# A change to a kernel

A Trainium2 kernel in raw Bass for eight cores. Each change is traced through the code before it is run; then its result is given, and at the end why.

## The inputs

From the reference program:

~~~python
D_MODEL = 1024
BATCH = 8
SEQ = 4096
DEPTH = 1
CTX_LEN = 256
GRID_W = 64
D_RNN = 1024
N_LRU_BLOCKS = 16
LRU_BLOCK = D_RNN // N_LRU_BLOCKS
CONV_W = 4
LRU_C = 8.0
N_HEADS = 16
HEAD_DIM = 64
D_NA = N_HEADS * HEAD_DIM
WIN_R = 8
WIN_C = 16
QBLK_C = 16
KBLK_C = 32
ROPE_BASE = 10000.0
N_EXPERTS = 16
D_EXPERT = 2048
EC_CAPACITY = 2
IN_SIZES = (D_RNN, D_RNN, D_NA, D_NA, D_NA, D_MODEL, D_MODEL)
N_IN = sum(IN_SIZES)
EPS = 1e-6
NEG_INF = -1e30
def setup_inputs(seed: int = 0) -> dict:
    key = jax.random.key(seed)
    ks = jax.random.split(key, 24)
    f32 = jnp.float32
    def nrm(k, shape, fan_in):
        return jax.random.normal(k, shape, f32) * (fan_in ** -0.5)
    def small(k, shape):
        return 0.02 * jax.random.normal(k, shape, f32)
    u = jax.random.uniform(ks[14], (DEPTH, 2, D_RNN), f32, minval=0.9, maxval=0.999)
    p = u ** (1.0 / LRU_C)
    lam = jnp.log(p) - jnp.log1p(-p)
    return {
        'x': jax.random.normal(ks[0], (BATCH, SEQ, D_MODEL), f32),
        'c': jax.random.normal(ks[1], (BATCH, D_MODEL), f32),
        'ctx': jax.random.normal(ks[2], (BATCH, CTX_LEN, D_MODEL), f32),
        'c_ctx': jax.random.normal(ks[3], (D_MODEL,), f32),
        'w_mod': nrm(ks[4], (DEPTH, D_MODEL, 6 * D_MODEL), D_MODEL),
        'b_mod': small(ks[5], (DEPTH, 6 * D_MODEL)),
        'w_in': nrm(ks[6], (DEPTH, D_MODEL, N_IN), D_MODEL),
        'b_in': small(ks[7], (DEPTH, N_IN)),
        'conv_w': nrm(ks[8], (DEPTH, CONV_W, D_RNN), CONV_W),
        'conv_b': small(ks[9], (DEPTH, D_RNN)),
        'lru_wa': nrm(ks[10], (DEPTH, 2, N_LRU_BLOCKS, LRU_BLOCK, LRU_BLOCK), LRU_BLOCK),
        'lru_ba': small(ks[11], (DEPTH, 2, D_RNN)),
        'lru_wi': nrm(ks[12], (DEPTH, 2, N_LRU_BLOCKS, LRU_BLOCK, LRU_BLOCK), LRU_BLOCK),
        'lru_bi': small(ks[13], (DEPTH, 2, D_RNN)),
        'lru_lambda': lam,
        'na_rpb': 0.1 * jax.random.normal(ks[15], (DEPTH, N_HEADS, 2 * WIN_R - 1, 2 * WIN_C - 1), f32),
        'w_proj_rnn': nrm(ks[16], (DEPTH, D_RNN, D_MODEL), D_RNN),
        'w_proj_na': nrm(ks[17], (DEPTH, D_NA, D_MODEL), D_NA),
        'w_out': nrm(ks[18], (DEPTH, D_MODEL, D_MODEL), D_MODEL),
        'w_router': nrm(ks[19], (DEPTH, D_MODEL, N_EXPERTS), D_MODEL),
        'w_exp_gate': nrm(ks[20], (DEPTH, N_EXPERTS, D_MODEL, D_EXPERT), D_MODEL),
        'w_exp_up': nrm(ks[21], (DEPTH, N_EXPERTS, D_MODEL, D_EXPERT), D_MODEL),
        'w_exp_down': nrm(ks[22], (DEPTH, N_EXPERTS, D_EXPERT, D_MODEL), D_EXPERT),
        'final_norm': 1.0 + small(ks[23], (D_MODEL,)),
    }
~~~

## The kernel

This version passes the check below. Parts that the changes do not touch are left out, as marked.

~~~python
import numpy as np
from contextlib import ExitStack
import concourse.bass as bass
import concourse.mybir as mybir
from concourse.bass_utils import run_bass_kernel_spmd
import ml_dtypes
F32 = mybir.dt.float32
BF16 = mybir.dt.bfloat16
I32 = mybir.dt.int32
U16 = mybir.dt.uint16
AF = mybir.ActivationFunctionType
ALU = mybir.AluOpType
D = 1024
NLAT = 4096
NCTX = 256
TE = NLAT + NCTX
# ... lines 17 to 25 left out
        self.off = SB_LO
    def sb(self, name, n, dtype=F32):
        size = {F32: 4, I32: 4, BF16: 2, U16: 2}[dtype]
        self.off = (self.off + 31) // 32 * 32
        t = self.nc.alloc_sbuf_tensor_at(name, [128, n], dtype, offset=self.off)
        self.off += n * size
        assert self.off <= SB_HI, (name, self.off)
        return t[:, :]
# ... lines 34 to 37 left out
    def wait_ge(self, sem, value):
        if value > self.seen.get(id(sem), 0):
            self.e.wait_ge(sem, value)
            self.seen[id(sem)] = value
def spans(n0, n1, step=512):
    return [(t, min(t + step, n1)) for t in range(n0, n1, step)]
def build_nc():
# ... lines 45 to 63 left out
    binv_d = din("bin_v", [128, D])
# ... lines 65 to 84 left out
    yrT_d = dscratch("yrT_s", [8, 128, 8, 512], BF16)
    ynT_d = dscratch("ynT_s", [8, 128, 8, 512], BF16)
    vall_d = dscratch("vall_s", [TE, 8 * 129], BF16)
    xn2_d = dscratch("xn2_s", [NLAT, D], BF16)
    modb_d = dscratch("modb_s", [128, 4096], F32)
    sg_d = dscratch("sg_s", [2, 8, 128, 8, 512], BF16)
    win_v = win_d.rearrange("(k p) n -> p k n", p=128)
    wmod_v = wmod_d.rearrange("(k p) j -> p k j", p=128)
    es = ExitStack()
    with es:
# ... lines 95 to 99 left out
        banks = [psum[:, 512 * i:512 * (i + 1)] for i in range(8)]
# ... lines 101 to 106 left out
        mem = Map(nc)
# ... lines 108 to 113 left out
        xnTv = xnT.rearrange("p (k t) -> p k t", k=8)
# ... lines 115 to 134 left out
        s_xin = ring("xin_in", 4)
# ... lines 136 to 148 left out
        def sp_prep(e, w):
# ... lines 150 to 155 left out
            for ti in range(34):
                src = ctx_d[ti * 128:(ti + 1) * 128, :] if ti < 2 else x_d[(ti - 2) * 128:(ti - 1) * 128, :]
# ... lines 158 to 234 left out
        def dve_prep(e, w):
# ... lines 236 to 254 left out
            for ti in range(34):
# ... lines 256 to 264 left out
                for k in (4, 5, 6, 7):
                    hb = 1
                    w.wait_ge(p_tr, 2 * ti + hb + 1)
                    e.tensor_scalar(out=xnTv[:, k, ti * 128:(ti + 1) * 128], in0=banks[2 * (ti % 3) + hb][:, (k % 4) * 128:(k % 4 + 1) * 128],
                                    scalar1=mpv[:, s_, 8 + k:9 + k], scalar2=mpv[:, s_, k:k + 1],
                                    op0=ALU.mult, op1=ALU.add).then_inc(d_ev, 1)
                if ti in MOD_AT:
# ... lines 272 to 274 left out
                    e.tensor_tensor(out=modrow[0:2, o:o + 512], in0=banks[7][0:2, :], in1=bmrow[0:2, o:o + 512], op=ALU.add).then_inc(d_mod, 1)
            for n in (4, 5):
                w.wait_ge(p_bc, n + 1)
                e.tensor_scalar(out=modb[:, n * 512:(n + 1) * 512], in0=banks[6 + n % 2][:, :], scalar1=1.0, scalar2=None,
                                op0=ALU.add).then_inc(d_bc, 1)
# ... lines 280 to 290 stand in the diff
        cb = mem.sb("cb", 8)
        lb = mem.sb("lb", 32)
        lam = mem.sb("lam", 16)
# ... lines 294 to 299 stand in the diff
        NSG = 4
        SGT = [mem.sb("SGT%d" % i, 1024, BF16) for i in range(NSG)]
# ... lines 302 to 310 left out
        p_lt, a_lt = sem("p_lru_tile"), sem("a_lru_tile")
        a_ex = sem("a_lru_exp")
        a_xcb = sem("a_xcb")
        d_cv, d_conv = sem("d_conv_step"), sem("d_conv")
        d_ix, d_ir, d_sc = sem("d_ixc"), sem("d_iroot"), sem("d_scan")
# ... lines 316 to 319 left out
        LT = {}
# ... lines 321 to 342 left out
        NB = 8
        def sum_chunk(t1):
            return max(t1 - NCTX - 1, 0) // 1024
        def sp_lru_consts(e, w):
            for (dst, src) in ((cw, convw_d), (cb, convb_d), (lb, lrub_d), (lam, lam_d), (binl, binpp_d)):
                e.dma_start(out=dst, in_=src).then_inc(s_lc, 16)
        def sp_lru(e, w):
            for i in range(64):
                u, t = divmod(2 * i, 8)
# ... lines 352 to 357 stand in the diff
            wlv = wl.rearrange("p (k n) -> p k n", k=8)
            if j:
                w.wait_ge(p_lt, LT["g", j - 1, 7] + 1)
            e.dma_start(out=wlv[:, :, 0:128], in_=win_v[:, :, j * 128:(j + 1) * 128]).then_inc(s_wl[j % 2], 16)
            e.dma_start(out=wlv[:, :, 128:256], in_=win_v[:, :, D + j * 128:D + (j + 1) * 128]).then_inc(s_wl[j % 2], 16)
        def load_wg4(e, w, j):
            w4v = wg4[j % 2].rearrange("p (g m) -> p g m", g=4)
            if j >= 2:
                w.wait_ge(p_lt, LT["z", j - 2, 1, 0, 8] + 1)
# ... lines 367 to 369 left out
        def load_wgc(e, w, u):
            if u >= 2:
                w.wait_ge(p_lt, LT["m", 8 * u - 9] + 1)
            e.dma_start(out=wgc[u % 2].rearrange("p (k n) -> p k n", k=8),
                        in_=win_v[:, :, 5 * D + u * 128:5 * D + (u + 1) * 128]).then_inc(s_wgc[u % 2], 16)
# ... lines 375 to 379 left out
        def pool_lru(e, w):
            load_wl(e, w, 1)
            for j in range(8):
                if j < 7:
                    load_wg4(e, w, j + 1)
                    load_wgc(e, w, 2 * j + 2)
# ... lines 386 to 391 stand in the diff
                    e.tensor_tensor(out=IB[1][:, c0:c1], in0=IB[0][:, c0:c1], in1=IB[1][:, c0:c1], op=ALU.add).then_inc(q_h, 1)
                w.wait_ge(d_yb, 4 * (j + 1))
                e.dma_start(out=yrT_d[:, :, j, :].rearrange("t p c -> p t c"),
                            in_=GY[j % 2].rearrange("p (t c) -> p t c", t=8)).then_inc(s_yr, 16)
            w.wait_ge(s_yr, 128)
        def pe_lru(e, w):
            def in_proj(j):
                wlv = wl.rearrange("p (k n) -> p k n", k=8)
                w.wait_ge(s_wl[j % 2], 32 * (j // 2 + 1))
                for kind, c0, tiles in (("x", 128, ETILES), ("g", 0, LTILES)):
                    for t, (t0, t1) in enumerate(tiles):
                        g = LT[kind, j, t]
                        w.wait_ge(a_lt, g - NB + 1)
# ... lines 405 to 418 left out
            def gates(j, d_, a_):
# ... lines 420 to 422 left out
                for t, (t0, t1) in enumerate(ETILES):
                    g = LT["z", j, d_, a_, t]
                    w.wait_ge(a_lt, g - NB + 1)
                    e.matmul(banks[g % NB][:, 0:t1 - t0], lhsT=w4v[:, d_ * 2 + a_, :], rhs=XCB[:, t0:t1],
                             start=True, stop=True).then_inc(p_lt, 1)
# ... lines 428 to 436 left out
            for j in range(8):
                if j < 7:
                    in_proj(j + 1)
# ... lines 440 to 445 stand in the diff
            w.wait_ge(a_lc, 1)
            e.activation(out=cneg, in_=cneg, func=AF.Ln, bias=epsc[:, 1:2], scale=1.0).then_inc(a_lc, 1)
            def in_proj(j):
                w.wait_ge(d_conv, j)
                for t, (t0, t1) in enumerate(ETILES):
                    g = LT["x", j, t]
                    w.wait_ge(p_lt, g + 1)
                    e.activation(out=XIN[:, t0:t1], in_=banks[g % NB][:, 0:t1 - t0], func=AF.Identity,
                                 bias=binl[:, 8 + j:9 + j], scale=1.0).then_inc(a_lt, 1)
                w.wait_ge(s_yr, 16 * (j - 1))
                for t, (t0, t1) in enumerate(LTILES):
                    g = LT["g", j, t]
                    w.wait_ge(p_lt, g + 1)
                    e.activation(out=GY[j % 2][:, t0 - NCTX:t1 - NCTX], in_=banks[g % NB][:, 0:t1 - t0],
                                 func=AF.Gelu_apprx_tanh, bias=binl[:, j:j + 1], scale=1.0).then_inc(a_lt, 1)
# ... lines 461 to 512 left out
        def dve_lru(e, w):
# ... lines 514 to 545 left out
            def scan(j, d_):
# ... lines 547 to 549 left out
                w.wait_ge(d_ix, 2 * (j + 1))
                e.tensor_tensor(out=Ib, in0=Ib, in1=XR, op=ALU.mult).then_inc(d_ir, 1)
                w.wait_ge(d_ir, n + 1)
                if d_ == 0:
                    e.tensor_tensor_scan(out=Ib, data0=AA, data1=Ib, initial=0.0, op0=ALU.mult, op1=ALU.add).then_inc(d_sc, 1)
                else:
                    e.tensor_tensor_scan(out=Ib[:, 0:NCTX][:, ::-1], data0=AA[:, 0:NCTX][:, ::-1], data1=Ib[:, 0:NCTX][:, ::-1],
                                         initial=0.0, op0=ALU.mult, op1=ALU.add).then_inc(d_cv, 1)
                    steps[0] += 1
                    w.wait_ge(d_cv, steps[0])
                    e.tensor_tensor_scan(out=Ib[:, NCTX:TE][:, ::-1], data0=AA[:, NCTX:TE][:, ::-1],
                                         data1=Ib[:, NCTX:TE][:, ::-1], initial=Ib[:, 0:1],
                                         op0=ALU.mult, op1=ALU.add).then_inc(d_sc, 1)
            conv(0)
            for j in range(8):
                ixc(j)
# ... lines 566 to 611 stand in the diff
        Wr = mem.sb("Wr", 8 * D, BF16)
        Wn = mem.sb("Wn", 8 * D, BF16)
        Wo = mem.sb("Wo", 8 * D, BF16)
        modb3 = mem.sb("modb3", 4096)
        wrt = mem.sb("wrt", 128)
        assert mem.off <= m_xnT
# ... lines 618 to 624 left out
        s_wq = ring("wq_in", 2)
        s_wv, s_bv, s_rpf = sem("wv_in"), sem("bv_in"), sem("rpf_in")
        s_cs = ring("cs_in", 2)
        q_one = sem("q_vones")
        q_z = sem("q_ebzero")
        p_qk, a_qk, p_rp = sem("p_qk"), sem("a_qk"), sem("p_rot")
        q_t1, d_t2, q_rope = sem("q_cos"), sem("d_sin"), sem("q_rope")
        a_rp = sem("a_bias")
        p_vp, d_vp = sem("p_v"), sem("d_v")
        s_vst = ring("v_out", 4)
        s_v = ring("v_in", 4)
        s_vc = ring("vc_in", 2)
# ... lines 637 to 682 left out
        for G in range(NU + 4):
# ... lines 684 to 690 left out
        for G in range(NU + 12):
            if rot_at(G) is not None:
                MISC.append(("r", rot_at(G)))
            if ytr_at(G) is not None:
                MISC.append(("y", ytr_at(G)))
        MISC_N = {job: i for i, job in enumerate(MISC)}
        def misc_free(w, job):
            i = MISC_N[job]
            if i:
                kind, n = MISC[i - 1]
                if kind == "r":
# ... lines 702 to 707 stand in the diff
            return (0, 1, 1, 2)[cb]
        def qk_tile(X):
            hp, i = divmod(X, 17)
            if i == 0:
                return hp, 1, 0, NCTX
            c, which = divmod(i - 1, 2)
            return hp, which, NCTX + 512 * c, NCTX + 512 * (c + 1)
        def sp_na(e, w):
            e.dma_start(out=binn, in_=binpp_d).then_inc(s_nc, 16)
            e.dma_start(out=rperm, in_=rperm_d).then_inc(s_nc, 16)
            def load_cs(k):
                c = k % 8
                w.wait_ge(d_t2, 2 * (k - 1))
                w.wait_ge(q_t1, 2 * (k - 1))
                e.dma_start(out=CS[k % 2][:, 0:512], in_=cos_d[:, c * 512:(c + 1) * 512]).then_inc(s_cs[k % 2], 16)
                e.dma_start(out=CS[k % 2][:, 512:1024], in_=sin_d[:, c * 512:(c + 1) * 512]).then_inc(s_cs[k % 2], 16)
            def load_rpf(i):
                w.wait_ge(a_rp, i)
                e.dma_start(out=rpf, in_=rpbg_d[i // 3, :, i % 3 * 576:(i % 3 + 1) * 576]).then_inc(s_rpf, 16)
            def load_vc(hp):
                w.wait_ge(p_pv, 32 * (hp - 1))
                e.dma_start(out=VC[hp % 2].rearrange("p (t c) -> p t c", t=2),
                            in_=vall_d[0:NCTX, hp * 129:(hp + 1) * 129].rearrange("(t p) c -> p t c", p=128)).then_inc(s_vc[hp % 2], 16)
            def load_v(q):
                hp, cb = divmod(q, 4)
                w.wait_ge(p_pv, 8 * (q - NVQ + 1))
                w.wait_ge(s_v[q % 4], 64 * (q // 4))
                src = vall_d[NCTX:TE, hp * 129:(hp + 1) * 129].rearrange("(g b k) c -> b k g c", b=4, k=64)
                for b in range(4):
                    e.dma_start(out=VT[q % NVQ][b * 32:(b + 1) * 32, :].rearrange("p (g c) -> p g c", g=16),
                                in_=src[b, kcol0(cb):kcol0(cb) + 32, :, :]).then_inc(s_v[q % 4], 16)
# ... lines 739 to 764 stand in the diff
                load_cs(k)
            load_rpf(6)
            for hp in range(8):
                for u in range(48):
                    G = 48 * hp + u
                    if u == 5 and hp:
                        w.wait_ge(d_yn, 8 * hp)
                        e.dma_start(out=ynT_d[:, :, hp - 1, :].rearrange("t p c -> p t c"),
                                    in_=YN.rearrange("p (t c) -> p t c", t=8)).then_inc(s_yn, 16)
# ... lines 774 to 779 left out
                    if u % 8 == 2 and 6 * hp + u // 8 + 7 < 48:
                        load_rpf(6 * hp + u // 8 + 7)
                    if G == 48 * 7 + 8:
                        w.wait_ge(p_qk, 136)
# ... lines 784 to 786 left out
            e.dma_start(out=ynT_d[:, :, 7, :].rearrange("t p c -> p t c"),
# ... lines 788 to 803 stand in the diff
                w.wait_ge(s_cs[k % 2], 32 * (k // 2 + 1))
                w.wait_ge(q_rope, n - 1)
                e.tensor_tensor(out=T1[n % 2], in0=QF[n % 2], in1=CS[k % 2][:, 0:512], op=ALU.mult).then_inc(q_t1, 1)
            def add(n):
                hp, i = divmod(n, 16)
                c, which = divmod(i, 2)
# ... lines 810 to 812 left out
                if which == 0:
                    e.tensor_tensor(out=QR[hp % 2][:, 512 * c:512 * (c + 1)], in0=T1[n % 2], in1=T2[n % 2], op=ALU.add).then_inc(q_rope, 1)
                else:
# ... lines 816 to 818 left out
                    for cb in range(4):
                        k0 = kcol0(cb)
                        ins = e.tensor_tensor(out=kv[:, cb, :, :], in0=t1[:, :, k0:k0 + 32], in1=t2[:, :, k0:k0 + 32], op=ALU.add)
                    ins.then_inc(q_rope, 1)
            for n in range(16):
                cos(n)
# ... lines 825 to 837 stand in the diff
                    add(rot_done_at(G))
            w.wait_ge(p_qk, 136)
            for i, (dstv, src) in enumerate(((Wrv, wpr_d), (Wnv, wpn_d), (Wov, wout_d))):
                e.dma_start(out=dstv, in_=src.rearrange("(k p) n -> p k n", p=128)).then_inc(s_w3[i], 16)
        def pe_na(e, w):
            def qk_half(X, half):
                hp, which, t0, t1 = qk_tile(X)
                wv_ = wq[hp % 2].rearrange("p (k n) -> p k n", k=8)
                w.wait_ge(s_wq[hp % 2], 32 * (hp // 2 + 1))
                w.wait_ge(a_qk, X - 1)
                for k in range(4 * half, 4 * half + 4):
                    ins = e.matmul(banks[5 + X % 2][:, 0:t1 - t0], lhsT=wv_[:, k, which * 128:(which + 1) * 128],
                                   rhs=xnTv[:, k, t0:t1], start=(k == 0), stop=(k == 7))
                if half:
                    ins.then_inc(p_qk, 1)
            def rot(n):
                w.wait_ge(s_nc, 32)
# ... lines 855 to 868 stand in the diff
                b0 = 2 * (G % 2)
                Kv = KC[hp % 2]
                Kl = KB[hp % 2][:, 2048 * cb:2048 * (cb + 1)]
# ... lines 872 to 920 left out
            def y_tr(F):
# ... lines 922 to 924 left out
                for t in range(4):
                    ins = e.transpose(bkv[:, t * 128:(t + 1) * 128], YB4[F % 2][:, t * 128:(t + 1) * 128], identb)
                ins.then_inc(p_yt, 1)
            for X in range(17):
                qk_half(X, 0)
# ... lines 930 to 938 stand in the diff
                if G + 1 < NU:
                    scores(G + 1)
                if G < NU and half_at(G) is not None:
                    qk_half(*half_at(G))
                if rot_at(G) is not None:
# ... lines 944 to 948 left out
        def act_na(e, w):
# ... lines 950 to 989 left out
            for G in range(NU):
# ... lines 991 to 993 left out
                hp, u = divmod(G, 48)
                if u % 8 == 1 and hp < 7:
                    bias(6 * hp + 6 + u // 8)
        def dve_na(e, w):
            def sin(n):
                k = n // 2
                w.wait_ge(p_rp, n + 1)
# ... lines 1001 to 1017 stand in the diff
                ebv = EB[L % 5].rearrange("p (h c) -> p h c", h=2)
                tab = expb[hp % 2].rearrange("p (h t k c) -> p h t k c", h=2, t=3, k=3)[:, :, :, ctype(q % 4), :]
# ... lines 1020 to 1043 left out
            def yn(F):
                q, half = divmod(F, 2)
                hp, cb = divmod(q, 4)
                w.wait_ge(s_yn, 16 * hp)
# ... lines 1048 to 1057 stand in the diff
                if rot_done_at(G) is not None:
                    sin(rot_done_at(G))
                if local_at(G) is not None:
                    q, T = local_at(G)
                    bias_mult(8 * q + T)
                if norm_at(G) is not None:
# ... lines 1064 to 1066 left out
        mem.off = m_xnT
        yr = [mem.sb("yr%d" % i, 8 * 512, BF16) for i in range(2)]
        yn = [mem.sb("yn%d" % i, 8 * 512, BF16) for i in range(2)]
        sgr = [mem.sb("sgr%d" % i, 8 * 512, BF16) for i in range(2)]
        sgn = [mem.sb("sgn%d" % i, 8 * 512, BF16) for i in range(2)]
        M1 = [mem.sb("M1_%d" % i, 512) for i in range(2)]
        M2 = [mem.sb("M2_%d" % i, 512) for i in range(2)]
        MX = [mem.sb("MX%d" % i, 8 * 512, BF16) for i in range(2)]
# ... lines 1075 to 1083 left out
        sc2b = modb3[:, 2048:3072]
        wrtv = wrt.rearrange("p (k n) -> p k n", k=8)
# ... lines 1086 to 1091 stand in the diff
        a_q1, a_q2, d_q3, d_xq, q_xq, a_xqb = (sem(n) for n in ("a_q_sumsq", "a_q_root", "d_q_rstd", "d_xq", "q_xq", "a_xqb"))
        p_qt, a_qt, d_qt = sem("p_xqT"), sem("a_xqT"), sem("d_xqT")
        p_lg, a_lg, d_lr, d_aff = sem("p_logit"), sem("a_logit"), sem("d_esum"), sem("d_aff")
        def b_at(s, lag):
            return s - lag if 0 <= s - lag < 32 else None
        NSLOT = 40
        def sp_proj(e, w):
            def load_blk(tb):
# ... lines 1100 to 1107 stand in the diff
                ti = b_at(s, 2)
                if ti is not None:
                    w.wait_ge(d_x1, 2 * (ti - 1))
                    e.dma_start(out=xt[ti % 2], in_=x_d[ti * 128:(ti + 1) * 128, :]).then_inc(s_xt[ti % 2], 16)
                if s % 4 == 2 and 0 < s // 4 < 7:
                    load_blk(s // 4 + 1)
# ... lines 1114 to 1120 stand in the diff
                    Wp = Wrv if br == 0 else Wnv
                    w.wait_ge(s_w3[br], 16)
                    w.wait_ge(d_z, n - 3)
# ... lines 1124 to 1127 left out
            def out(ti):
                tb, s_ = divmod(ti, 4)
                mxv = MX[tb % 2].rearrange("p (k t) -> p k t", k=8)
                w.wait_ge(q_mx, 8 * (tb + 1))
# ... lines 1132 to 1138 left out
            def turn(ti):
                w.wait_ge(q_xq, ti + 1)
                w.wait_ge(a_lg, ti)
                w.wait_ge(d_qt, ti)
                for hb in range(2):
                    for kk in range(4):
                        ins = e.transpose(banks[6 + hb][:, kk * 128:(kk + 1) * 128],
                                          xq[ti % 3][:, (hb * 4 + kk) * 128:(hb * 4 + kk + 1) * 128], identf)
                    ins.then_inc(p_qt, 1)
            def logits(ti):
                xTv = xqT[ti % 2].rearrange("p (k t) -> p k t", k=8)
                w.wait_ge(s_wrt, 16)
                w.wait_ge(a_qt, ti + 1)
                w.wait_ge(d_qt, ti + 1)
                for k in range(8):
                    ins = e.matmul(banks[6][:, 0:16], lhsT=xTv[:, k, :], rhs=wrtv[:, k, :], start=(k == 0), stop=(k == 7))
                ins.then_inc(p_lg, 1)
            for s in range(NSLOT):
# ... lines 1157 to 1174 stand in the diff
                    gsrc = (sgr if br == 0 else sgn)[sl].rearrange("p (k t) -> p k t", k=8)
                    w.wait_ge(p_z, n + 1)
                    e.tensor_tensor(out=(M1 if br == 0 else M2)[c % 2], in0=banks[n % 4][:, :], in1=gsrc[:, c, :], op=ALU.mult).then_inc(d_z, 1)
            def resid(ti):
                xs = ti % 2
                w.wait_ge(s_xt[xs], 16 * (ti // 2 + 1))
                w.wait_ge(s_x1[xs], 16 * (ti // 2))
                w.wait_ge(a_q1, ti - 1)
                for hf in range(2):
                    w.wait_ge(p_o, 2 * ti + hf + 1)
                    e.tensor_tensor(out=x1[xs][:, hf * 512:(hf + 1) * 512], in0=banks[4 + hf][:, :],
                                    in1=xt[xs][:, hf * 512:(hf + 1) * 512], op=ALU.add).then_inc(d_x1, 1)
# ... lines 1187 to 1194 left out
            def turn(ti):
                w.wait_ge(p_qt, 2 * ti + 2)
                w.wait_ge(p_lg, ti - 1)
                e.tensor_copy(out=xqT[ti % 2][:, 512:1024], in_=banks[7][:, :]).then_inc(d_qt, 1)
            def affinity(ti):
                sb_ = stB[:, (ti % 8) * 2:(ti % 8) * 2 + 2]
                w.wait_ge(a_lg, ti + 1)
                e.reciprocal(out=sb_[:, 1:2], in_=sb_[:, 0:1]).then_inc(d_lr, 1)
                w.wait_ge(d_lr, ti + 1)
                e.tensor_scalar(out=affT[:, ti * 16:(ti + 1) * 16], in0=affT[:, ti * 16:(ti + 1) * 16], scalar1=sb_[:, 1:2],
# ... lines 1205 to 1216 stand in the diff
                    w.wait_ge(s_mb3, 16)
                    for k in (2 * s, 2 * s + 1):
# ... lines 1219 to 1239 stand in the diff
                    e.dma_start(out=out_d[ti * 128:(ti + 1) * 128, :], in_=x1[ti % 2]).then_inc(s_x1[ti % 2], 16)
                if b_at(s, 6) is not None:
                    ti = b_at(s, 6)
# ... lines 1243 to 1247 left out
        def act_proj(e, w):
            def sumsq(ti):
# ... lines 1250 to 1255 left out
                e.activation(out=sa[:, 1:2], in_=sa[:, 0:1], func=AF.Sqrt, bias=epsc[:, 0:1], scale=1.0 / D).then_inc(a_q2, 1)
# ... lines 1257 to 1261 left out
            def turn(ti):
                w.wait_ge(p_qt, 2 * ti + 1)
                w.wait_ge(p_lg, ti - 1)
                e.activation(out=xqT[ti % 2][:, 0:512], in_=banks[6][:, :], func=AF.Identity).then_inc(a_qt, 1)
            def expo(ti):
                sb_ = stB[:, (ti % 8) * 2:(ti % 8) * 2 + 2]
                w.wait_ge(p_lg, ti + 1)
                w.wait_ge(d_aff, ti - 7)
# ... lines 1270 to 1280 stand in the diff
        idxf = mem.sb("idxf", 64)
        idxi = mem.sb("idxi", 64, I32)
# ... lines 1283 to 1323 left out
        mem7.off = m_keep
# ... lines 1325 to 1330 left out
        mem7.off = max(mem7.off, mem.off)
# ... lines 1332 to 1343 left out
        def load_gu(e, w, ex, half):
            n = 2 * ex + half
            sl = n % 2
# ... lines 1347 to 1351 left out
        def load_d(e, w, ex, half):
            n = 2 * ex + half
            sl = n % 3
# ... lines 1355 to 1512 left out
        def pe_moe(e, w):
            def turn(ex, k):
                n = 8 * ex + k
                xev = XE[ex % 2].rearrange("p (s d) -> p s d", s=4)
                bkv = banks[k % 2].bitcast(BF16)
                w.wait_ge(s_xe[ex % 2], XE0 + 64 * (ex // 2 + 1))
                if k == 0:
                    w.wait_ge(d_slot, 3 * min(ex + 1, NE - 1) + 1)
                if k % 2:
                    w.wait_ge(d_xt, n // 2)
                else:
                    w.wait_ge(a_xt, n // 2)
                for s_ in range(4):
                    ins = e.transpose(bkv[:, s_ * 128:(s_ + 1) * 128], xev[:, s_, k * 128:(k + 1) * 128], identb)
                ins.then_inc(p_xt, 1)
            for k in range(8):
                turn(0, k)
            for ex in range(NE):
# ... lines 1531 to 1533 left out
                for f in range(16):
                    half, fc = divmod(f, 8)
# ... lines 1536 to 1612 left out
        mem.off = m_persist
        fnb = mem.sb("fnb", D)
        xo = [mem.sb("xo%d" % i, D) for i in range(8)]
        yo = [mem.sb("yo%d" % i, D) for i in range(4)]
# ... lines 1617 to 1623 stand in the diff
        d_yo, Y0 = d_xnf, 34
        def sp_final(e, w):
            e.dma_start(out=fnb, in_=fnb_d).then_inc(s_fn, 16)
            for ti in range(32):
                w.wait_ge(d_yo, Y0 + ti - 7)
                e.dma_start(out=xo[ti % 8], in_=out_d[ti * 128:(ti + 1) * 128, :]).then_inc(s_xo[ti % 8], 16)
            for i in range(4):
                w.wait_ge(s_yo[i], YO0 + 128)
        def act_final(e, w):
            for ti in range(32):
                w.wait_ge(s_xo[ti % 8], XO0[ti % 8] + 16 * (ti // 8 + 1))
                e.activation(out=junkf, in_=xo[ti % 8], func=AF.Square, accum_out=sf[:, ti:ti + 1]).then_inc(a_f1, 1)
                w.wait_ge(a_f1, F0 + ti + 1)
                e.activation(out=sf[:, 32 + ti:33 + ti], in_=sf[:, ti:ti + 1], func=AF.Sqrt, bias=epsc[:, 0:1], scale=1.0 / D).then_inc(a_f2, 1)
# ... lines 1638 to 1856 left out
~~~

## The check

Each version is built for the chip and then run in the instruction-level simulator with its race detector on. The run must end, and the outputs must be finite and agree with the reference within bounds. A version can fail by a data race, a semaphore race, a deadlock, NaN or inf, wrong values, a read of memory that it has not written, or a refusal by the build. The simulator fills memory that was never written with NaN and refuses most reads of bytes that still belong to an earlier tile. The race detector takes semaphore waits and drains, with what follows from them, as order. Queue order serves between TensorE's matmuls and transposes, except in the row-tile case below; on another engine it does not order a compute instruction's write after an earlier compute instruction's read, whatever the distance. It also counts as data races, when nothing orders them, two engines on one PSUM bank and 32-partition quadrant, reads included; two matmuls from different row tiles of one tiling mode into one bank and quadrant; and two Pool instructions in which different Q7 cores both read or both write the same 16 partitions, the cores being counted from each operand's start partition. A wait on an engine's compute instruction covers its earlier compute instructions. Most reads of SBUF or PSUM bytes last written under another tensor's name are refused, padding included.

## Change 1, to the kernel above

~~~diff
--- before.py
+++ after.py
@@ -280,11 +280,13 @@
         m_prep = mem.off
         mem.off = m_xnT
         XR = mem.sb("XR", TE)
+        m_xc = mem.off
         XC = mem.sb("XC", TE)
         AA = mem.sb("AA", TE)
         IB = [mem.sb("I0", TE), mem.sb("I1", TE)]
         XCB = mem.sb("XCB", TE, BF16)
         GY = [mem.sb("GY%d" % i, NLAT, BF16) for i in range(2)]
+        m_xin2 = mem.off
         XIN = mem.sb("XIN", TE, BF16)
         assert mem.off >= m_prep
         cw = mem.sb("cw", 32)
@@ -294,6 +296,8 @@
         cneg = mem.sb("cneg", 16)
         cneg2 = mem.sb("cneg2", 16)
         binl = mem.sb("binl", 56)
+        mem.off = (mem.off + 31) // 32 * 32
+        m_wl = mem.off
         wl = mem.sb("wl", 8 * 256, BF16)
         wg4 = [mem.sb("wg4_%d" % i, 4 * 128, BF16) for i in range(2)]
         wgc = [mem.sb("wgc%d" % i, 8 * 128, BF16) for i in range(2)]
@@ -352,6 +356,10 @@
                 w.wait_ge(a_lt, LT["m", 2 * i + 1] + 1)
                 e.dma_start(out=sg_d[u // 8, t:t + 2, :, u % 8, :].rearrange("t p c -> p t c"),
                             in_=SGT[i % NSG].rearrange("p (t c) -> p t c", t=2)).then_inc(s_sg[i % NSG], 16)
+            w.wait_ge(d_conv, 8)
+            e.dma_start(out=bvb, in_=binv_d).then_inc(s_bv, 16)
+            for j in range(NV2):
+                store_v(e, w, j)
             for i in range(NSG):
                 w.wait_ge(s_sg[i], 16 * 16)
         def load_wl(e, w, j):
@@ -386,6 +394,15 @@
                     load_wgc(e, w, 2 * j + 3)
                 if j < 6:
                     load_wl(e, w, j + 2)
+                if j == 7:
+                    w.wait_ge(p_lt, LT["g", 7, 7] + 1)
+                    load_wq(e, w, 0)
+                    w.wait_ge(d_conv, 8)
+                    for i in range(4):
+                        e.memset(VS[i], 1.0).then_inc(q_one, 1)
+                    w.wait_ge(a_xcb, 8)
+                    w.wait_ge(d_ix, 16)
+                    e.dma_start(out=WVv, in_=win_v[:, :, 4 * D:5 * D]).then_inc(s_wv, 16)
                 w.wait_ge(d_sc, 2 * (j + 1))
                 for c in range(4):
                     c0, c1 = NCTX + 1024 * c, NCTX + 1024 * (c + 1)
@@ -440,6 +457,8 @@
                 gates(j, 1, 0)
                 if j < 7:
                     block_gates(j + 1)
+            for j in range(NV2):
+                v_proj(e, w, j)
         def act_lru(e, w):
             w.wait_ge(s_lc, 80)
             e.activation(out=cneg, in_=lam, func=AF.Exp, scale=-1.0).then_inc(a_lc, 1)
@@ -566,46 +585,56 @@
                 scan(j, 0)
                 if j < 7:
                     conv(j + 1)
+                else:
+                    for v in range(8):
+                        v_evac(e, w, v)
                 scan(j, 1)
                 w.wait_ge(a_lt, LT["g", j, 7] + 1)
                 for c in range(4):
+                    if j == 7:
+                        v_evac(e, w, 8 + 2 * c)
+                        v_evac(e, w, 9 + 2 * c)
                     c0, c1 = NCTX + 1024 * c, NCTX + 1024 * (c + 1)
                     w.wait_ge(q_h, 4 * j + c + 1)
                     gy = GY[j % 2][:, 1024 * c:1024 * (c + 1)]
                     e.tensor_tensor(out=gy, in0=IB[1][:, c0:c1], in1=gy, op=ALU.mult).then_inc(d_yb, 1)
+            for v in range(16, NV2):
+                v_evac(e, w, v)
         mem.off = m_xnT
+        CS = [mem.sb("CS%d" % i, 1024) for i in range(2)]
         binn = mem.sb("binn", 56)
         rperm = mem.sb("rperm", 128, BF16)
-        CS = [mem.sb("CS%d" % i, 1024) for i in range(2)]
-        wq = [mem.sb("wq%d" % i, 8 * 256, BF16) for i in range(2)]
+        NVQ = 5
+        VT = [mem.sb("VT%d" % i, 16 * 129, BF16) for i in range(NVQ)]
+        expb = [mem.sb("expb%d" % i, 2 * 1728, BF16) for i in (1, 0)][::-1]
         QR = [mem.sb("QR%d" % i, NLAT, BF16) for i in range(2)]
+        KB = [mem.sb("KB%d" % i, 4 * 2048, BF16) for i in range(2)]
         KC = [mem.sb("KC%d" % i, NCTX, BF16) for i in range(2)]
-        KB = [mem.sb("KB%d" % i, 4 * 2048, BF16) for i in range(2)]
-        NVQ = 5
-        m_vt = mem.off
-        VT = [mem.sb("VT%d" % i, 16 * 129, BF16) for i in range(NVQ)]
         VC = [mem.sb("VC%d" % i, 2 * 129, BF16) for i in range(2)]
-        expb = [mem.sb("expb%d" % i, 2 * 1728, BF16) for i in range(2)]
-        rpf = mem.sb("rpf", 576)
-        m_eb = mem.off
-        EB = [mem.sb("EB%d" % i, 1024, BF16) for i in range(5)]
-        EC = [mem.sb("EC%d" % i, 1024, BF16) for i in range(3)]
-        QF = [mem.sb("QF%d" % i, 512, BF16) for i in range(2)]
         T1 = [mem.sb("T1_%d" % i, 512) for i in range(2)]
         T2 = [mem.sb("T2_%d" % i, 512) for i in range(2)]
+        QF = [mem.sb("QF0", 512, BF16)]
+        EC = [mem.sb("EC%d" % i, 1024, BF16) for i in range(3)]
+        YB4 = [mem.sb("YB4_%d" % i, 512, BF16) for i in range(2)]
+        assert mem.off <= m_xin2
+        mem.off = m_xin2
+        YN = mem.sb("YN", NLAT, BF16)
+        mem.off = m_xin2 + 4096 + 4 * 1056
+        QF.append(mem.sb("QF1", 512, BF16))
         RD = mem.sb("RD", 8)
-        YB4 = [mem.sb("YB4_%d" % i, 512, BF16) for i in range(2)]
-        m_yn = mem.off
-        YN = mem.sb("YN", NLAT, BF16)
-        mem.off = m_vt + 4128
+        assert mem.off <= m_wl
+        mem.off = m_wl
+        wq = [mem.sb("wq%d" % i, 8 * 256, BF16) for i in range(2)]
+        EB = [mem.sb("EB%d" % i, 1024, BF16) for i in range(5)]
+        rpf = mem.sb("rpf", 576)
+        mem.off = m_xin2
+        bvb = mem.sb("bvb", 1024)
+        VS = [mem.sb("VS%d" % i, 516, BF16) for i in range(4)]
+        assert mem.off <= m_xin2 + 8704
+        mem.off = m_xc
         WV = mem.sb("WV", 8 * 1024, BF16)
-        assert mem.off <= m_vt + NVQ * 4128
-        mem.off = m_eb
-        bvb = mem.sb("bvb", 1024)
-        mem.off = m_yn
-        VS = [mem.sb("VS%d" % i, 516, BF16) for i in range(4)]
-        assert mem.off <= m_yn + 8192
         WVv = WV.rearrange("p (k n) -> p k n", k=8)
+        NV2 = 20
         mem.off = m_persist
         affT = mem.sb("affT", 32 * 16)
         m_aff = mem.off
@@ -702,6 +731,45 @@
                     w.wait_ge(d_t2, n + 1)
                 else:
                     w.wait_ge(d_yn, n + 1)
+        def v_bank(j):
+            return (len(LT) + j) % NB if j < NV2 else j % 4
+        def v_jobs(X):
+            return range(NV2 + X * (68 - NV2) // 17, NV2 + (X + 1) * (68 - NV2) // 17)
+        def load_wq(e, w, hp):
+            wv_ = wq[hp % 2].rearrange("p (k n) -> p k n", k=8)
+            w.wait_ge(p_qk, 17 * (hp - 1))
+            for i_, base in enumerate((2 * D, 3 * D)):
+                e.dma_start(out=wv_[:, :, i_ * 128:(i_ + 1) * 128],
+                            in_=win_v[:, :, base + hp * 128:base + (hp + 1) * 128]).then_inc(s_wq[hp % 2], 16)
+        def store_v(e, w, j):
+            half, ti = divmod(j, 34)
+            w.wait_ge(d_vp, j + 1)
+            e.dma_start(out=vall_d[ti * 128:(ti + 1) * 128, half * 516:(half + 1) * 516], in_=VS[j % 4]).then_inc(s_vst[j % 4], 16)
+        def v_proj(e, w, j):
+            half, ti = divmod(j, 34)
+            w.wait_ge(s_wv, 16)
+            if j < NV2:
+                w.wait_ge(a_lt, min(len(LT) + j - NB + 1, len(LT)))
+                w.wait_ge(d_vp, j - NB + 1)
+            elif j < NV2 + 4:
+                w.wait_ge(d_vp, NV2)
+            else:
+                w.wait_ge(d_vp, j - 3)
+            for k in range(8):
+                ins = e.matmul(banks[v_bank(j)], lhsT=xnTv[:, k, ti * 128:(ti + 1) * 128], rhs=WVv[:, k, half * 512:(half + 1) * 512],
+                               start=(k == 0), stop=(k == 7))
+            ins.then_inc(p_vp, 1)
+        def v_evac(e, w, j):
+            half = j // 34
+            w.wait_ge(s_bv, 16)
+            w.wait_ge(q_one, 4)
+            w.wait_ge(p_vp, j + 1)
+            w.wait_ge(s_vst[j % 4], 16 * (j // 4))
+            vsv = VS[j % 4].rearrange("p (n c) -> p n c", n=4)
+            pvv = banks[v_bank(j)].rearrange("p (n h c) -> p n h c", n=4, h=2)
+            bvv = bvb[:, half * 512:(half + 1) * 512].rearrange("p (n h c) -> p n h c", n=4, h=2)
+            e.tensor_tensor(out=vsv[:, :, 0:64], in0=pvv[:, :, 0, :], in1=bvv[:, :, 0, :], op=ALU.add)
+            e.tensor_tensor(out=vsv[:, :, 65:129], in0=pvv[:, :, 1, :], in1=bvv[:, :, 1, :], op=ALU.add).then_inc(d_vp, 1)
         def kcol0(cb):
             return min(max(16 * cb - 8, 0), 32)
         def ctype(cb):
@@ -739,26 +807,22 @@
             for k in range(2):
                 load_cs(k)
             load_rpf(0)
-            e.dma_start(out=bvb, in_=binv_d).then_inc(s_bv, 16)
-            for k in range(2, 8):
-                load_cs(k)
-                if k > 2:
-                    load_rpf(k - 2)
-            def store_v(j):
-                half, ti = divmod(j, 34)
-                w.wait_ge(d_vp, j + 1)
-                e.dma_start(out=vall_d[ti * 128:(ti + 1) * 128, half * 516:(half + 1) * 516], in_=VS[j % 4]).then_inc(s_vst[j % 4], 16)
-            for j in range(68):
-                store_v(j)
-                if j == 40:
+            for X in range(17):
+                if X % 2 == 0 and 4 <= X < 16:
+                    load_cs(X // 2)
+                if X % 3 == 0 and X:
+                    load_rpf(X // 3)
+                for j in v_jobs(X):
+                    store_v(e, w, j)
+                if X == 7:
                     for i in range(4):
                         w.wait_ge(s_vst[i], 16 * (9 if i < 2 else 8))
                     load_vc(0)
                     load_v(0)
+                    load_v(1)
             for i in range(4):
                 w.wait_ge(s_vst[i], 16 * 17)
             w.wait_ge(p_vp, 68)
-            load_v(1)
             load_v(2)
             load_v(3)
             for k in range(8, 10):
@@ -788,16 +852,6 @@
                         in_=YN.rearrange("p (t c) -> p t c", t=8)).then_inc(s_yn, 16)
             w.wait_ge(s_yn, 128)
         def pool_na(e, w):
-            def load_wq(hp):
-                wv_ = wq[hp % 2].rearrange("p (k n) -> p k n", k=8)
-                w.wait_ge(p_qk, 17 * (hp - 1))
-                for i_, base in enumerate((2 * D, 3 * D)):
-                    e.dma_start(out=wv_[:, :, i_ * 128:(i_ + 1) * 128],
-                                in_=win_v[:, :, base + hp * 128:base + (hp + 1) * 128]).then_inc(s_wq[hp % 2], 16)
-            load_wq(0)
-            e.dma_start(out=WVv, in_=win_v[:, :, 4 * D:5 * D]).then_inc(s_wv, 16)
-            for i in range(4):
-                e.memset(VS[i], 1.0).then_inc(q_one, 1)
             def cos(n):
                 k = n // 2
                 w.wait_ge(a_qk, 17 * (n // 16) + n % 16 + 2)
@@ -825,13 +879,13 @@
                 if n:
                     add(n - 1)
             add(15)
-            load_wq(1)
+            load_wq(e, w, 1)
             w.wait_ge(d_vp, 68)
             for i in range(5):
                 e.memset(EB[i], 0.0).then_inc(q_z, 1)
             for G in range(NU):
                 if G % 48 == 2 and G // 48 < 6:
-                    load_wq(G // 48 + 2)
+                    load_wq(e, w, G // 48 + 2)
                 if rot_at(G) is not None:
                     cos(rot_at(G))
                 if rot_done_at(G) is not None:
@@ -855,14 +909,6 @@
                 w.wait_ge(a_qk, 17 * (n // 16) + n % 16 + 2)
                 misc_free(w, ("r", n))
                 e.matmul(banks[7], lhsT=rperm, rhs=QF[n % 2], start=True, stop=True).then_inc(p_rp, 1)
-            def v_proj(j):
-                half, ti = divmod(j, 34)
-                w.wait_ge(s_wv, 16)
-                w.wait_ge(d_vp, j - 3)
-                for k in range(8):
-                    ins = e.matmul(banks[j % 4], lhsT=xnTv[:, k, ti * 128:(ti + 1) * 128], rhs=WVv[:, k, half * 512:(half + 1) * 512],
-                                   start=(k == 0), stop=(k == 7))
-                ins.then_inc(p_vp, 1)
             def scores(G):
                 hp, q, kind, i = unit(G)
                 cb = q % 4
@@ -930,9 +976,9 @@
                 qk_half(X, 1)
                 if X >= 2:
                     rot(X - 2)
+                for j in v_jobs(X):
+                    v_proj(e, w, j)
             rot(15)
-            for j in range(68):
-                v_proj(j)
             w.wait_ge(d_vp, 68)
             scores(0)
             for G in range(NU + 12):
@@ -1001,17 +1047,6 @@
                 w.wait_ge(s_cs[k % 2], 32 * (k // 2 + 1))
                 w.wait_ge(q_rope, n - 1)
                 e.tensor_tensor(out=T2[n % 2], in0=banks[7], in1=CS[k % 2][:, 512:1024], op=ALU.mult).then_inc(d_t2, 1)
-            def v_evac(j):
-                half = j // 34
-                w.wait_ge(s_bv, 16)
-                w.wait_ge(q_one, 4)
-                w.wait_ge(p_vp, j + 1)
-                w.wait_ge(s_vst[j % 4], 16 * (j // 4))
-                vsv = VS[j % 4].rearrange("p (n c) -> p n c", n=4)
-                pvv = banks[j % 4].rearrange("p (n h c) -> p n h c", n=4, h=2)
-                bvv = bvb[:, half * 512:(half + 1) * 512].rearrange("p (n h c) -> p n h c", n=4, h=2)
-                e.tensor_tensor(out=vsv[:, :, 0:64], in0=pvv[:, :, 0, :], in1=bvv[:, :, 0, :], op=ALU.add)
-                e.tensor_tensor(out=vsv[:, :, 65:129], in0=pvv[:, :, 1, :], in1=bvv[:, :, 1, :], op=ALU.add).then_inc(d_vp, 1)
             def bias_mult(L):
                 q, T = divmod(L, 8)
                 hp = q // 4
@@ -1048,10 +1083,12 @@
                 w.wait_ge(p_yt, F + 1)
                 out = YN.rearrange("p (r c) -> p r c", c=64)[:, 32 * half:32 * half + 32, 16 * cb:16 * cb + 16]
                 e.tensor_copy(out=out, in_=banks[7].bitcast(BF16)[:, 0:512].rearrange("p (r c) -> p r c", c=16)).then_inc(d_yn, 1)
-            for n in range(16):
-                sin(n)
-            for j in range(68):
-                v_evac(j)
+            for X in range(17):
+                if X >= 2:
+                    sin(X - 2)
+                for j in v_jobs(X):
+                    v_evac(e, w, j)
+            sin(15)
             for i in range(4):
                 w.wait_ge(s_vst[i], 16 * 17)
             for G in range(NU + 12):
@@ -1086,6 +1123,7 @@
         d_wo = sem("d_wout")
         s_blk = ring("blk_in", 2)
         s_xt = ring("xt_in", 2)
+        s_sgb, SGB0 = s_vc, 64
         p_z, d_z, q_mx = sem("p_z"), sem("d_z"), sem("q_mix")
         p_o, d_x1 = sem("p_out"), sem("d_x1")
         s_x1, s_xn2 = ring("x1_out", 2), ring("xn2_out", 2)
@@ -1100,8 +1138,10 @@
                 sl = tb % 2
                 w.wait_ge(p_z, 16 * (tb - 1))
                 w.wait_ge(d_z, 16 * (tb - 1))
-                for buf, src in ((yr[sl], yrT_d), (yn[sl], ynT_d), (sgr[sl], sg_d[0]), (sgn[sl], sg_d[1])):
+                for buf, src in ((yr[sl], yrT_d), (yn[sl], ynT_d)):
                     e.dma_start(out=buf.rearrange("p (k t) -> p k t", k=8), in_=src[tb]).then_inc(s_blk[sl], 16)
+                for buf, src in ((sgr[sl], sg_d[0]), (sgn[sl], sg_d[1])):
+                    e.dma_start(out=buf.rearrange("p (k t) -> p k t", k=8), in_=src[tb]).then_inc(s_sgb[sl], 16)
             load_blk(0)
             load_blk(1)
             for s in range(NSLOT):
@@ -1114,7 +1154,7 @@
         def pe_proj(e, w):
             def z(tb, c):
                 sl = tb % 2
-                w.wait_ge(s_blk[sl], 64 * (tb // 2 + 1))
+                w.wait_ge(s_blk[sl], 32 * (tb // 2 + 1))
                 for br in range(2):
                     n = 16 * tb + 2 * c + br
                     ysrc = (yr if br == 0 else yn)[sl].rearrange("p (k t) -> p k t", k=8)
@@ -1157,18 +1197,18 @@
                 tb, p = divmod(s, 4)
                 if tb < 8:
                     z(tb, 2 * p)
-                if b_at(s, 8) is not None:
-                    logits(b_at(s, 8))
+                if b_at(s, 7) is not None:
+                    turn(b_at(s, 7))
                 if tb < 8:
                     z(tb, 2 * p + 1)
                 if b_at(s, 4) is not None:
                     out(b_at(s, 4))
                 if b_at(s, 7) is not None:
-                    turn(b_at(s, 7))
+                    logits(b_at(s, 7))
         def dve_proj(e, w):
             def mix(tb, c):
                 sl = tb % 2
-                w.wait_ge(s_blk[sl], 64 * (tb // 2 + 1))
+                w.wait_ge(s_sgb[sl], SGB0 + 32 * (tb // 2 + 1))
                 w.wait_ge(q_mx, 8 * tb + c - 1)
                 for br in range(2):
                     n = 16 * tb + 2 * c + br
@@ -1205,12 +1245,15 @@
                                 scalar2=None, op0=ALU.mult).then_inc(d_aff, 1)
             for s in range(NSLOT + 1):
                 tb, p = divmod(s, 4)
+                if tb < 8:
+                    mix(tb, 2 * p)
                 if b_at(s, 5) is not None:
                     norm(b_at(s, 5))
+                if b_at(s, 7) is not None:
+                    turn(b_at(s, 7))
                 if b_at(s, 8) is not None:
-                    turn(b_at(s, 8))
+                    affinity(b_at(s, 8))
                 if tb < 8:
-                    mix(tb, 2 * p)
                     mix(tb, 2 * p + 1)
                 if s < 4:
                     w.wait_ge(s_w3[2], 16)
@@ -1219,21 +1262,22 @@
                         e.tensor_tensor(out=Wov[:, k, :], in0=Wov[:, k, :], in1=modb3[:, 0:1024], op=ALU.mult).then_inc(d_wo, 1)
                 if b_at(s, 4) is not None:
                     resid(b_at(s, 4))
-                if b_at(s, 9) is not None:
-                    affinity(b_at(s, 9))
         def pool_proj(e, w):
+            def mix(tb, c):
+                mxv = MX[tb % 2].rearrange("p (k t) -> p k t", k=8)
+                w.wait_ge(p_o, 8 * (tb - 1))
+                w.wait_ge(d_z, 16 * tb + 2 * c + 2)
+                e.tensor_tensor(out=mxv[:, c, :], in0=M1[c % 2], in1=M2[c % 2], op=ALU.add).then_inc(q_mx, 1)
             for s in range(NSLOT):
                 tb, p = divmod(s, 4)
+                if tb < 8:
+                    mix(tb, 2 * p)
                 if b_at(s, 5) is not None:
                     ti = b_at(s, 5)
                     w.wait_ge(d_xq, ti + 1)
                     e.tensor_tensor(out=xq[ti % 3], in0=xq[ti % 3], in1=sh2b, op=ALU.add).then_inc(q_xq, 1)
                 if tb < 8:
-                    mxv = MX[tb % 2].rearrange("p (k t) -> p k t", k=8)
-                    w.wait_ge(p_o, 8 * (tb - 1))
-                    for c in (2 * p, 2 * p + 1):
-                        w.wait_ge(d_z, 16 * tb + 2 * c + 2)
-                        e.tensor_tensor(out=mxv[:, c, :], in0=M1[c % 2], in1=M2[c % 2], op=ALU.add).then_inc(q_mx, 1)
+                    mix(tb, 2 * p + 1)
                 if b_at(s, 4) is not None:
                     ti = b_at(s, 4)
                     w.wait_ge(d_x1, 2 * ti + 2)
@@ -1270,11 +1314,11 @@
                 e.activation(out=affT[:, ti * 16:(ti + 1) * 16], in_=banks[6][:, 0:16], func=AF.Exp, accum_out=sb_[:, 0:1]).then_inc(a_lg, 1)
             for s in range(NSLOT + 1):
                 if b_at(s, 8) is not None:
-                    turn(b_at(s, 8))
+                    expo(b_at(s, 8))
+                if b_at(s, 7) is not None:
+                    turn(b_at(s, 7))
                 if b_at(s, 5) is not None:
                     cast(b_at(s, 5))
-                if b_at(s, 8) is not None:
-                    expo(b_at(s, 8))
                 if b_at(s, 4) is not None:
                     sumsq(b_at(s, 4))
         mem.off = m_aff
@@ -1617,7 +1661,7 @@
         junkf = mem.sb("junkf", D)
         sf = mem.sb("sf", 64)
         s_fn = sem("fn_in")
-        s_xo, XO0 = s_xin + s_blk + s_xt, (144, 144, 128, 128, 256, 256, 256, 256)
+        s_xo, XO0 = s_xin + s_blk + s_xt, (144, 144, 128, 128, 128, 128, 256, 256)
         s_yo, YO0 = s_wm, 48
         a_f1, a_f2, F0 = a_ss, a_rs, 34
         d_f3, F3 = d_rc, 36
~~~

### Trace

1. Hunks in order.
- 280/294: marks `m_xc`, `m_xin2`, `m_wl`.
- 352: SP loads `bvb` and stores V tiles 0..19 in the LRU phase.
- 386: Pool at j == 7 loads wq0, memsets VS, loads WV.
- 440: PE runs `v_proj` 0..19 at the LRU end.
- 566: DVE evacuates them around `scan(7, 1)` and the d_yb products. The NA layout is rebuilt.
- 702: shared `v_bank`, `v_jobs`, `load_wq`, `store_v`, `v_proj`, `v_evac`.
- 739 to 1048: V jobs 20..67 interleave with the 17 qk tiles on SP, PE and DVE.
- 1086 to 1157: s_blk splits into s_blk and `s_sgb` (= s_vc, base 64). `turn` and `logits` move.
- 1205 to 1270: DVE, Pool and ACT orders in proj.
- 1617: XO0 changes.

2. Layout, in bytes from m_xnT. LRU: XR 0, XC 17408, AA 34816, I0 52224, I1 69632, XCB 87040, GY 95744..112128, XIN 112128..120832, small constants to 121536 = m_wl, wl to 125632, wg4 to 127680, wgc to 131776, SGT to 139968.
NA: CS 0..8192, binn 8192, rperm to 8672, VT 8672..29312, expb1 29312..36224, expb0 ..43136, QR ..59520, KB ..92288, KC ..93312, VC ..94400 rounded, T1/T2 ..102592, QF0 ..103616, EC ..109760, YB4 ..111808, under 112128. YN ends at 120320. bvb 112128..116224; VS ..120424, under 120832. QF1 120448..121472, RD to 121504, under 121536. wq 121536..129728, EB ..139968, rpf ..142272. WV 17408..33792.
All printed asserts hold. The old NA end was 141792, so growth is 480 bytes. SB_HI and the persistent size are left out, so the total cannot be formed.

3. Which overlays are live inside the LRU phase? wq0 on wl, bvb and VS on XIN, WV on XC. Other NA buffers are written in the NA phase. The earlier NA code loaded CS with waits of zero or less over live LRU bytes, so a phase separation is implied; its lines are left out.

4. wq0 on wl: `w.wait_ge(p_lt, LT["g", 7, 7] + 1)` covers in_proj(7), the last reader. Closed. VS and bvb on XIN: both wait d_conv 8. ACT's `in_proj(j)` writes XIN after `d_conv, j`, so 8 means conv(7) is done. Closed. WV on XC waits `a_xcb, 8` and `d_ix, 16`; `scan` waits `d_ix, 2 * (j + 1)`, so 16 includes ixc(7). Even if a_xcb counted finer, ixc(7) needs i-gates computed from the finished XCB, so the cast is ordered too.

5. Does the LRU tail deadlock? DVE evacuates V 0..7 before scan(7, 1). v_proj(0) follows gates(7, 1, 0) on PE and waits a_lt >= len-7; v_proj(7) waits len. ACT's last tiles need XR released by scan(7, 0), which DVE has issued already. The exact ACT waits are left out, but AA and XR are the single buffers that scan(7, 0) frees. Pool issues WV before it waits d_sc 16. SP reaches bvb after its 64 SG stores, which need only ACT. v_evac(4) needs store 0, which SP issues after bvb. v_proj(8) waits d_vp 1, so its bank is free. v_evac 8..15 sit in pairs, each pair before the q_h wait of its c, and their own waits need only PE and SP. No cycle is seen.

6. VS contents: memset 1.0 leaves column 64 of each 129 as ones; `v_evac` writes 0:64 and 65:129 after q_one 4. The operand in PSUM is only one of the two inputs. VS reuse waits `s_vst[j % 4]` at 16*(j//4), so one DMA at a time is on each ring semaphore.

7. NA V jobs: X=0 gives 20, 21; X=5 gives 34, 35; X=7 gives 39..41; X=16 ends at 67. Banks j%4 avoid qk banks 5, 6 and rot bank 7. v_proj 20..23 waits d_vp 20; 24 waits 21, that is, bank 0 freed by v_evac(20). DVE runs sin(X-2) before the jobs of X, matching PE rot(X-2). Rot(14) at X=16 needs sin(13), done at DVE X=15.

8. SP order: load_cs(2) at X=4 waits d_t2 2 (sin(1), DVE X=3); load_cs(7) at X=14 waits 12 (sin(11), X=13). Each precedes its use at sin(4) and sin(14). load_rpf(1) at X=3 waits a_rp 1, so bias(0) must come on ACT before PE stalls. With stores up to 27, v_evac reaches 31 and v_proj 35, so qk(6) still completes while SP waits. ACT's order is left out. The old SP loop also put load_rpf(1) before load_cs(4), so bias already interleaves with qk there, though that bounds it only loosely. Open, mild.

9. load_v(0), load_v(1) at X=7: jobs to 41 are stored, and the waits 9, 9, 8, 8 cover stores 0..33. Store 36 cannot be issued before s_vst[0] reaches 144, since v_evac(36) waits it. VT0 and VT1 end at 16928, below WV. VT2 (16928..21056) overlaps WV, and load_v(2) follows `w.wait_ge(p_vp, 68)`.

10. expb1 overlaps WV up to 33792. Is it written early? bias(0..5) serve hp 0, hence expb[0]; the reversed list gives expb[0] the upper place 36224. bias(6) comes at G=1 on ACT, after scores that PE issues behind all v_proj. YN over VS and bvb: DVE waits all s_vst at 272 and yn follows PE work that waited d_vp 68. Closed.

11. Proj semaphores: s_vc gets four 16s per slot over eight hp, 64 = SGB0. Each block adds 32 to s_blk and s_sgb; z and mix wait those. load_blk waits p_z and d_z of the old block, so its increments are ordered. s_blk ends at 4*32 = 128, matching XO0; s_xin and s_xt entries are unchanged.

12. Proj order at slot s: PE turn(s-7) needs q_xq(s-6) from Pool slot s-2 and a_lg(s-7) from expo(s-8), whose logits were at PE slot s-1. PE logits(s-7) waits a_qt and d_qt s-6; ACT turn follows expo, DVE turn follows mix(2p) and norm(s-5). norm needs sumsq(s-5) at ACT slot s-1. mix(2p+1) on DVE needs z(2p+1), issued after PE turn and before logits. Pool's first mix precedes its xq add, which waits norm of the same slot. No cycle. Bank 6: turn waits expo, logits wait both copies. xqT reuse waits p_lg ti-1. Last indices: turn 31 at s=38, expo and affinity 31 at s=39, in range.

13. No fault is found. The riskiest new access is the WV load over XC, closed by `w.wait_ge(d_ix, 16)`. The residual doubt is ACT's unseen bias order against load_rpf, and the unseen space limit. The forecast is a pass.

Verdict before the run: it passes the check (chance of passing: 84 in 100).

### Result

The version passed the check. It also gave the right result on a Trainium2 chip.

## Why change 1 passed

A near version failed with a data race:

~~~text
RaceCondition: Single-core race (core 0)
WRITE(QF1_125) without proper synchronization with prior op READ(VS3_139) that updates v_out3 to 96, but this WRITE only waited on v_out3 >= 80. The prior op is SDMA packets on HWDGE queue of SP (qSPDynamicHW) engines 0,1,2,3,4,5,6,7,8,9,10,11,12,13,14,15 (#141 on engine 0).
Prior Instruction I-34947 :  SP DMACopy out=[dt.bfloat16@vall_s_set+3038208:[[1032, 128], [1, 516]]] in=[dt.bfloat16@VS3_139_set:[[516, 128], [1, 516]]] queue=qSPDynamicHW mode=Copy oob_is_err=True cce_op=AluOpType.bypass single_packet=False ant_dge_precooked=True  update:S[v_out3]+=16
[cut]
~~~

From that version to this one:

~~~diff
--- before.py
+++ after.py
@@ -620,4 +620,5 @@
         mem.off = m_xin2
         YN = mem.sb("YN", NLAT, BF16)
+        mem.off = m_xin2 + 4096 + 4 * 1056
         QF.append(mem.sb("QF1", 512, BF16))
         RD = mem.sb("RD", 8)
~~~

The tight place is `QF1`, packed next to the V staging buffers that now stay live through the qk tiles. Counted from `m_xin2`, `bvb` fills 0..4096 and each `VS` takes 1032 bytes on a 1056-byte pitch, so `VS3` is 7264..8296. `YN` ends at 8192.

Without `mem.off = m_xin2 + 4096 + 4 * 1056`, `QF1` starts at 8192 and shares 104 bytes with `VS3`. With the line it starts at 8320, past `VS3`, and `RD` still ends at or below `m_wl`.

Address is the only protection, because `QF1` is filled during the qk tiles while `store_v` is still reading `VS3`. The message names the pair. Its DRAM offset 3038208 equals 23*128*1032, so the read is the store of j = 23, the sixth on slot 3, hence 96. The 80 matches `w.wait_ge(s_vst[j % 4], 16 * (j // 4))` in `v_evac(23)`, which covers only the five earlier stores. The message does not print the chain by which the write came to know 80.

The rule is from the message: a write needs to be ordered after an earlier DMA read of those bytes, for instance by a wait for its full count. The DMA page agrees that only the full increment means completion.

The trace in hindsight. The forecast was right. Step 2 decided it by numbers: "VS ..120424" and "QF1 120448..121472" leave 24 bytes between them; recounted, both hold. It did not say that `QF1` is written while `VS3` is being stored, and step 13 named the `WV` load as the riskiest access instead. Step 3 (phase separation), step 5 (ACT's waits, `XR` freed), step 8 (bias order) and step 10 (which `expb` a bias fills) rested on left-out lines. The result settles step 8's `load_rpf` doubt, with no deadlock, and the unseen space limit.

To carry over. When a change keeps staging buffers live into a phase whose buffers are packed over the same bytes, add up each overlay's start and end with padding, and check every buffer written in that phase against the last DMA store still reading there.
